# A change to a kernel

A Trainium2 kernel in raw Bass. Each change is traced through the code before it is run; then its result is given, and at the end why.

## The inputs

From the reference program:

~~~python
D_MODEL = 1024
BATCH = 1
SEQ = 256
DEPTH = 1
EPS = 1e-6
ROPE_THETA = 10000.0
Q_BLOCK = 128
A_HEADS = 8
A_HEAD_DIM = 64
A_WIDTH = A_HEADS * A_HEAD_DIM
MOBA_BLOCK = 256
MOBA_TOPK = 3
B_HEADS = 8
B_NOPE = 64
B_ROPE = 32
B_QK = B_NOPE + B_ROPE
B_V = 64
B_Q_RANK = 384
B_KV_RANK = 256
B_WIDTH = B_HEADS * B_V
D_FF = 4 * D_MODEL
IN_SPLITS = (A_WIDTH, A_WIDTH, A_WIDTH, B_Q_RANK, B_KV_RANK, B_ROPE, D_MODEL, D_MODEL)
IN_WIDTH = sum(IN_SPLITS)
kernel_name = "hybrid_gated_moba_mla_block"
_drawn_inputs = setup_inputs
def setup_inputs(seed: int = 0) -> dict:
    key = jax.random.key(seed)
    ks = jax.random.split(key, 15)
    def dense(k, fan_in, shape):
        return jax.random.normal(k, shape, jnp.float32) * fan_in ** -0.5
    def gain(k, shape):
        return 1.0 + 0.02 * jax.random.normal(k, shape, jnp.float32)
    return {
        "x": jax.random.normal(ks[0], (BATCH, SEQ, D_MODEL), jnp.float32),
        "g_mix": gain(ks[1], (DEPTH, D_MODEL)),
        "w_in": dense(ks[2], D_MODEL, (DEPTH, D_MODEL, IN_WIDTH)),
        "b_gate": 0.02 * jax.random.normal(ks[3], (DEPTH, 2, D_MODEL), jnp.float32),
        "g_cq": gain(ks[4], (DEPTH, B_Q_RANK)),
        "w_q_up": dense(ks[5], B_Q_RANK, (DEPTH, B_Q_RANK, B_HEADS * B_QK)),
        "g_ckv": gain(ks[6], (DEPTH, B_KV_RANK)),
        "w_kv_up": dense(ks[7], B_KV_RANK, (DEPTH, B_KV_RANK, B_HEADS * (B_NOPE + B_V))),
        "w_o_a": dense(ks[8], A_WIDTH, (DEPTH, A_WIDTH, D_MODEL)),
        "w_o_b": dense(ks[9], B_WIDTH, (DEPTH, B_WIDTH, D_MODEL)),
        "w_out": dense(ks[10], D_MODEL, (DEPTH, D_MODEL, D_MODEL)),
        "g_mlp": gain(ks[11], (DEPTH, D_MODEL)),
        "w_ff1": dense(ks[12], D_MODEL, (DEPTH, D_MODEL, D_FF)),
        "w_ff2": dense(ks[13], D_FF, (DEPTH, D_FF, D_MODEL)),
        "g_final": gain(ks[14], (D_MODEL,)),
    }
def setup_inputs(seed=0):
    import zlib
    import numpy as np
    out = dict(_drawn_inputs(seed))
    spreads = {}
    factors = {'g_mix': 8.0, 'b_gate': 8.0, 'g_cq': 8.0, 'g_ckv': 8.0, 'g_mlp': 9.054, 'g_final': 8.278}
    for name, (base, spread) in spreads.items():
        noise = np.random.default_rng([zlib.crc32(name.encode()), seed]).standard_normal(out[name].shape)
        drawn = base * np.exp(spread * noise) if base else spread * noise
        out[name] = jnp.asarray(drawn.astype(out[name].dtype))
    for name, factor in factors.items():
        out[name] = (out[name] * factor).astype(out[name].dtype)
    return out
~~~

## The kernel

This version passes the check below. Parts that the changes do not touch are left out, as marked.

~~~python
from contextlib import ExitStack
import numpy as np
import concourse.bass as bass
from concourse import mybir
F32 = mybir.dt.float32
F32R = mybir.dt.float32r
BF16 = mybir.dt.bfloat16
ALU = mybir.AluOpType
ACT = mybir.ActivationFunctionType
AX_X = mybir.AxisListType.X
P = 128
SEQ, D = 256, 1024
TT = SEQ // P
KT = D // P
A_HEADS, A_DIM = 8, 64
A_WIDTH = A_HEADS * A_DIM
B_HEADS, B_NOPE, B_ROPE, B_V = 8, 64, 32, 64
B_QK = B_NOPE + B_ROPE
Q_RANK, KV_RANK = 384, 256
# ... lines 20 to 23 left out
SCALE_B = float(B_QK) ** -0.5
MASKED = -3.0e38
ROOT_D = float(D) ** 0.5
QUART = 256
HALF = 512
COL_QA, COL_KA, COL_VA = 0, A_WIDTH, 2 * A_WIDTH
COL_CQ = 3 * A_WIDTH
COL_CKV = COL_CQ + Q_RANK
CKV_W = KV_RANK + B_ROPE
COL_GATE = COL_CKV + CKV_W
CQ, CKV, KA, QA, VA, QB0, QB1, KVB0, KVB1, GATE0 = range(10)
NGATE = 2 * D // HALF
CHUNKS = GATE0 + NGATE
SHAPE = {CQ: (Q_RANK, KT), CKV: (CKV_W, KT), KA: (HALF, KT), QA: (HALF, KT), VA: (HALF, KT),
         QB0: (4 * B_QK, 3), QB1: (4 * B_QK, 3), KVB0: (HALF, 2), KVB1: (HALF, 2)}
SHAPE.update({GATE0 + n: (HALF, KT) for n in range(NGATE)})
SLOTS = 4
SLOT_W = 2048
UNITS_OF = {}
# ... lines 43 to 47 left out
U_GATE = UNITS_OF[GATE0][0]
# ... lines 49 to 53 left out
AHEAD = SLOTS - 1
GROUPS = [(path, t, range(h + odd, h + (8 >> t), 2)) for path in range(2) for t in range(TT)
          for h in range(0, 8, 8 >> t) for odd in range(2)]
# ... lines 57 to 61 left out
S_BANK = 4
O_GROUP = [max(g for g in range(NG) if GROUPS[g][:2] == (path, t)) for path in range(2) for t in range(TT)]
T_BANK = (6, 4)
O_BANK = 7
QK_BANK = (7, 4, 5, 6)
# ... lines 67 to 78 stand in the diff
LEFTS = 7 * P
B11, T1, B21, B22, T3, T2, T4 = range(7)
P1, P2, P3, P4, P5, P6, P7 = 5, 2, 1, 6, 0, 3, 7
PRODUCTS = ((P1, A11, B11), (P4, A22, T4), (P7, S3, T3), (P5, S1, T1), (P2, A12, B21), (P6, S2, T2), (P3, S4, B22))
FAST = FF_CHUNKS - 1
def rope_tables(dim):
    half = dim // 2
    inv = np.power(np.float32(ROPE_THETA), -np.arange(half, dtype=np.float32) / np.float32(half))
    ang = np.arange(SEQ, dtype=np.float32)[:, None] * inv.astype(np.float32)[None, :]
# ... lines 88 to 91 left out
def hybrid_block(nc, x, g_mix, w_in, b_gate, g_cq, w_q_up, g_ckv, w_kv_up, w_o_a, w_o_b, w_out,
# ... lines 93 to 101 left out
    with ExitStack() as ctx:
        def sb(name, shape, dt):
            return ctx.enter_context(nc.sbuf_tensor(name, shape, dt))
        def sem(name):
            return ctx.enter_context(nc.semaphore(name))
        raw = sb("raw", [P, SLOTS, SLOT_W], F32)
        whi = sb("whi", [P, SLOTS, SLOT_W], F32R)
        wlo = sb("wlo", [P, SLOTS, SLOT_W], F32R)
        xs = sb("xs", [P, TT, D], F32)
        xT_hi = sb("xT_hi", [P, KT, SEQ], F32R)
        xT_lo = sb("xT_lo", [P, KT, SEQ], F32R)
        lat_hi = sb("lat_hi", [P, 8, SEQ], F32R)
        lat_lo = sb("lat_lo", [P, 8, SEQ], F32R)
        qkT_b = sb("qkT_b", [P, 2, 8, SEQ], F32)
        rows = sb("rows", [P, 4, HALF], F32)
        prob = sb("prob", [P, 4, HALF], F32)
        k_rope = sb("k_rope", [P, TT, B_ROPE], F32)
        k_tmp = sb("k_tmp", [P, 2, B_ROPE], F32)
        tab_a = sb("tab_a", [P, 2, TT, A_DIM], F32)
        tab_b = sb("tab_b", [P, 2, TT, B_ROPE], F32)
        ident = sb("ident", [P, P], F32)
# ... lines 123 to 135 left out
        with ExitStack() as mixer:
            gates = mixer.enter_context(nc.sbuf_tensor("gates", [P, TT, 2 * D], F32))
            v_a = mixer.enter_context(nc.sbuf_tensor("v_a", [P, TT, A_WIDTH], F32))
            v_b = mixer.enter_context(nc.sbuf_tensor("v_b", [P, TT, B_HEADS * B_V], F32))
            qkT_a = mixer.enter_context(nc.sbuf_tensor("qkT_a", [P, 2, 4, SEQ], F32))
# ... lines 141 to 144 left out
        ps = ctx.enter_context(nc.psum_tensor("ps", [P, 8, HALF], F32))
        N_MIX, N_CQ, N_CKV, N_MLP, N_FIN = 0, 2, 4, 6, 8
        R_QA, R_QB = 10, 12
        SSQ_MLP, SSQ_FIN = 6, 10
        cq_rows = gates[:, 1, 0:TT * Q_RANK].rearrange("p (t n) -> p t n", t=TT)
        ckv_rows = gates[:, 1, TT * Q_RANK:TT * (Q_RANK + KV_RANK)].rearrange("p (t n) -> p t n", t=TT)
        g_mlp_row = qkT_b[:, 1, 0:4, :].rearrange("p a b -> p (a b)")
        g_fin_row = qkT_b[:, 1, 4:8, :].rearrange("p a b -> p (a b)")
# ... lines 153 to 158 left out
        left_raw = [rows[:, 2 * p:2 * p + 2, :].rearrange("p a b -> p (a b)") for p in range(2)]
        p1_copy, v_sum, q_sum = t3_raw[:, 0, :], t3_raw[:, 1, :], t24_raw[:, 0, :]
        final_rows = qkT_b[:, 0, :, :].rearrange("p (t a) b -> p t (a b)", t=TT)
# ... lines 162 to 165 left out
        gcol_ready = sem("gcol_ready")
        warm_ready = sem("warm_ready")
        tab_landed = sem("tab_landed")
        bias_landed = sem("bias_landed")
        grow_landed = sem("grow_landed")
        k_landed = [sem(f"k_landed{k}") for k in range(3)]
        k_high = sem("k_high")
        k_low = sem("k_low")
        first_landed = sem("first_landed")
        raw_landed = [sem(f"raw_landed{s}") for s in range(SLOTS)]
        out_stored = sem("out_stored")
        zeroed = sem("zeroed")
        const_ready = sem("const_ready")
        whi_ready = sem("whi_ready")
# ... lines 180 to 182 left out
        x_turned = sem("x_turned")
        xT_hi_done = sem("xT_hi_done")
        xT_lo_done = sem("xT_lo_done")
# ... lines 186 to 192 left out
        latT_hi = sem("latT_hi")
        latT_lo = sem("latT_lo")
        rope_part = sem("rope_part")
# ... lines 196 to 201 stand in the diff
        masked = sem("masked")
        max_ready = sem("max_ready")
        p_ready = sem("p_ready")
# ... lines 205 to 279 left out
        def bcast(ap, n):
            return ap.unsqueeze(1).broadcast_to([P, n, ap.shape[-1]])
        def unit_source(u):
            for c in range(CHUNKS):
                first, n, kts = UNITS_OF[c]
                if first <= u < first + n:
# ... lines 286 to 288 left out
                    if c in (KVB0, KVB1):
                        return w_kv_v[:, :, (c - KVB0) * w:(c - KVB0 + 1) * w]
                    col = {CQ: COL_CQ, CKV: COL_CKV, KA: COL_KA, QA: COL_QA, VA: COL_VA}.get(
                        c, COL_GATE + (c - GATE0) * HALF)
                    return w_in_v[:, k0:k0 + kts, col:col + w]
# ... lines 294 to 305 left out
        def _(sp):
            def load_unit(u):
                s, src = u % SLOTS, unit_source(u)
                dst = raw[:, s, 0:unit_width(u)].rearrange("p (k n) -> p k n", k=src.shape[1])
                if u >= SLOTS:
                    sp.wait_ge(wlo_ready, 2 * (u - SLOTS) + 2)
                sp.dma_start(dst, src).then_inc(raw_landed[s], 16)
            def load_first(u, k0, k1, landed):
                src = unit_source(u)
                dst = raw[:, u, 0:unit_width(u)].rearrange("p (k n) -> p k n", k=src.shape[1])
                sp.dma_start(dst[:, k0:k1, :], src[:, k0:k1, :]).then_inc(landed, 16)
            def load_x(t):
                sp.dma_start(xs[:, t, :], x_v[:, t, :]).then_inc(x_landed[t], 16)
            def ff_slot(j):
                return raw[:, (U_FF + j) % SLOTS, :]
# ... lines 321 to 331 left out
            def load_w2(c, p):
                if c == 1:
                    sp.wait_ge(wlo_ready, 2 * (U_FF + 2 + p) + 2)
                elif c > 1:
                    sp.wait_ge(w2_lo, 4 * (2 * (c - 2) + p) + 4)
                sp.dma_start(ff_slot(2 + p).rearrange("p (f n) -> p f n", f=2),
                             w2_rows(c, p)).then_inc(raw_landed[(U_FF + 2 + p) % SLOTS], 16)
                if 1 <= c < FAST:
                    sp.dma_start(t3_raw[:, p, :], w2_rows(c, p)[:, 0, HALF:D]).then_inc(t3_landed[p], 16)
# ... lines 341 to 349 stand in the diff
                load_unit(u)
            for p in range(2):
                sp.wait_ge(wlo_ready, 2 * (U_FF + p - SLOTS) + 2)
# ... lines 353 to 370 left out
            for n in range(2):
                cols = slice(HALF + n * QUART, HALF + (n + 1) * QUART)
# ... lines 373 to 377 left out
        def _(pool):
            pool.memset(ident[:, :], 0.0).then_inc(zeroed, 1)
# ... lines 380 to 383 left out
            for m in (ident, ident_h):
# ... lines 385 to 395 left out
            def inverse_root(src, dst, w, width, rest=EPS):
                pool.tensor_scalar(var[:, dst:dst + w], src, 1.0 / width, rest, ALU.mult,
# ... lines 398 to 400 left out
                pool.tensor_tensor(rstd[:, dst:dst + w], var[:, dst:dst + w], neg_half[:, 0:w],
# ... lines 402 to 404 left out
            def scaled(src, dst, factor):
                pool.tensor_scalar(rstd[:, dst:dst + TT], rstd[:, src:src + TT], factor, None,
# ... lines 407 to 423 left out
            def sum_blocks(c, p):
# ... lines 425 to 427 left out
                pool.dma_start(raw[:, s, HALF:2 * HALF], rows_of[:, 0, 0:HALF], accum_op=ALU.add)\
# ... lines 429 to 457 left out
        def _(act):
            def copy(dst, src, scale=1.0):
                return nc.scalar.activation(dst, src, ACT.Copy, scale=scale)
            def high(u, h):
                s, w = u % SLOTS, unit_width(u) // 2
                if u == 1:
                    act.wait_ge((first_landed, raw_landed[1])[h], 16)
                elif h == 0:
                    act.wait_ge(raw_landed[s], 16 * (u // SLOTS + 1))
                    if u >= SLOTS:
                        act.wait_ge(*used(u - SLOTS))
                copy(whi[:, s, h * w:(h + 1) * w], raw[:, s, h * w:(h + 1) * w]).then_inc(whi_ready, 1)
            def high_unit(u):
                high(u, 0)
                high(u, 1)
            def squares(src, n, col, junk):
                nc.scalar.activation(junk, src, ACT.Square, accum_out=ssq[:, col:col + 1]).then_inc(ssq_done, 1)
# ... lines 475 to 477 left out
            def qkT_copy(e):
                act.wait_ge(qk_turned, e + 1)
                bank = QK_BANK[e % 4]
                src = ps[:, bank, :].rearrange("p (b s) -> p b s", b=4)
# ... lines 482 to 496 stand in the diff
                    h = 4 * (c - KVB0)
                    copy(v_b[:, t, h * B_V:(h + 4) * B_V].rearrange("p (h n) -> p h n", h=4),
                         src[:, :, B_NOPE:B_NOPE + B_V], r)
                else:
# ... lines 501 to 507 stand in the diff
            act.dma_start(grow[:, :], g_mix[0].rearrange("(k p) -> k p", p=P)).then_inc(gmix_landed, 16)
            act.wait_ge(zeroed, 4)
            nc.scalar.activation(rrow[:, 0, 0:TT], neg_half[:, :], ACT.Exp)
            act.wait_ge(gains_turned, 1)
# ... lines 512 to 547 stand in the diff
                squares(xs[:, t, :], D, N_MIX + t, rows[:, 2 * t:2 * t + 2, :].rearrange("p a b -> p (a b)"))
                high_unit(2 + t)
            high_unit(4)
            act.wait_ge(rstd_done, RSTD_MIX)
            for t in range(TT):
                copy(cq_rows[:, t, :], chunk(CQ, t), rstd[:, N_MIX + t:N_MIX + t + 1]).then_inc(lat_rows, 1)
            act.wait_ge(lat_rows, 2)
            for t in range(TT):
                squares(cq_rows[:, t, :], Q_RANK, N_CQ + t, prob[:, 2 + t, 0:Q_RANK])
            high_unit(5)
            high_unit(6)
            for t in range(TT):
                copy(ckv_rows[:, t, :], chunk(CKV, t)[:, 0:KV_RANK],
# ... lines 561 to 566 left out
            copy(gcol[:, KT:KT + 5], ps[:, GLAT_BANK, 0:5]).then_inc(gcol_ready, 1)
            act.wait_ge(gcol_ready, 2)
            for k in range(5):
                if k % 2 == 0:
                    act.wait_ge(latT, k // 2 + 1)
                copy(lat_hi[:, k, :], ps[:, 4 + k // 2, (k % 2) * SEQ:(k % 2 + 1) * SEQ],
                     gcol[:, KT + k:KT + k + 1]).then_inc(latT_hi, 1)
            high_unit(8)
            high_unit(9)
# ... lines 576 to 581 stand in the diff
            qkT_copy(3)
            for t in range(TT):
                copy(v_a[:, t, :], chunk(VA, t), rstd[:, N_MIX + t:N_MIX + t + 1]).then_inc(act_read, 1)
# ... lines 585 to 589 left out
            qkT_copy(4)
            qkT_copy(5)
            up_both(KVB0)
            high_unit(16)
            qkT_copy(6)
            qkT_copy(7)
            def exps(g):
# ... lines 597 to 601 left out
                for i, h in enumerate(heads):
                    cols = slice(i * keys, (i + 1) * keys)
# ... lines 604 to 613 left out
            def oT_high(j):
                path, t = divmod(j, 2)
                act.wait_ge(pv_done, O_GROUP[j] + 1)
                copy(oT_hi[:, path, :, t * P:(t + 1) * P],
                     ps[:, O_BANK, :].rearrange("p (b s) -> p b s", b=4)).then_inc(oT_hi_done, 1)
            def pT_copy(g):
                act.wait_ge(p_turned, g + 1)
                if g >= 2:
                    act.wait_ge(pv_done, g - 1)
                copy(prob[:, 2 + g % 2, :], ps[:, T_BANK[g % 2], :]).then_inc(pT_ready, 1)
# ... lines 624 to 631 stand in the diff
                if 2 * pair - 1 in O_GROUP:
                    oT_high(O_GROUP.index(2 * pair - 1))
                exps(2 * pair)
                exps(2 * pair + 1)
                high(U_GATE + AHEAD + 1 + pair, 0)
                pT_copy(2 * pair)
                pT_copy(2 * pair + 1)
                high(U_GATE + AHEAD + 1 + pair, 1)
                if pair in (2, 4):
                    tanh_rows(pair // 2 - 1)
            oT_high(3)
            tanh_rows(NGATE - 2)
            high_unit(U_GATE + AHEAD + 1 + PAIRS)
            tanh_rows(NGATE - 1)
            def turned_high(j, done, ready, t, half, scale=1.0):
                act.wait_ge(done, j + 1)
                copy(xT_hi[:, 4 * half:4 * half + 4, t * P:(t + 1) * P],
# ... lines 649 to 658 left out
            def res_squares(i, done, col):
                act.wait_ge(done, i + 1)
                t, n = divmod(i, 2)
                squares(xs[:, t, n * HALF:(n + 1) * HALF], HALF, col + i, prob[:, i, :])
            res_squares(0, res_done, SSQ_MLP)
            res_squares(1, res_done, SSQ_MLP)
            high(30, 0)
            turned_high(0, h_turned, hT_hi, 0, 0)
            turned_high(1, h_turned, hT_hi, 0, 1)
            high(30, 1)
            high(31, 0)
            res_squares(2, res_done, SSQ_MLP)
            high(31, 1)
# ... lines 672 to 682 left out
            def high_w1(c, p):
                s, w = ff_landed(c, p), SLOT_W // 2
                act.wait_ge(u_done, c * 2 + p - 1)
                for h in range(2):
                    copy(whi[:, s, h * w:(h + 1) * w], raw[:, s, h * w:(h + 1) * w]).then_inc(w1_hi, 1)
            def high_blocks(c, p):
                s, w = ff_landed(c, 2 + p), SLOT_W // 2
                act.wait_ge(w2_used, c * 2 + p - 1)
                copy(whi[:, s, w:], raw[:, s, w:]).then_inc(w2_hi, 1)
                act.wait_ge(t1_summed[p], c * 16)
                copy(whi[:, s, 0:w], raw[:, s, 0:w]).then_inc(w2_hi, 1)
            def high_t24(c, p):
                act.wait_ge(t24_ready, c * 2 + p - 1)
                copy(t24_hi[p], t24_raw[:, :, :].rearrange("p a b -> p (a b)")).then_inc(w2_hi, 1)
            def high_t3(c, p):
                act.wait_ge(t3_summed[p], c * 16)
                copy(t3_hi[p], t3_raw[:, p, :]).then_inc(w2_hi, 1)
            def high_last(p):
                s, w = ff_landed(FAST, 2 + p), SLOT_W // 2
                act.wait_ge(w2_used, FAST * 2 + p - 1)
                for h in range(2):
                    copy(whi[:, s, h * w:(h + 1) * w], raw[:, s, h * w:(h + 1) * w]).then_inc(last_hi, 1)
            def relu_square(c, p):
# ... lines 706 to 708 left out
                nc.scalar.activation(rows[:, 2 * p + 1, :], prob[:, p, :], ACT.Square).then_inc(u_sq, 1)
            def lefts_high(c, p):
                act.wait_ge(w2_used, c * 2 + p - 1)
                act.wait_ge(s_part, c * 6 + 3 * p - 3)
                copy(left_hi_of[p][:, 0:LEFTS], left_raw[p][:, 0:LEFTS]).then_inc(left_hi, 1)
            def u_high(p):
                act.wait_ge(u_sq, FAST * 2 + p + 1)
                act.wait_ge(w2_used, FAST * 2 + p - 1)
                copy(left_hi_of[p][:, HALF:], left_raw[p][:, HALF:]).then_inc(uT_hi_done, 1)
# ... lines 718 to 741 left out
            copy(lat_hi[:, 0:4, 0:P], ps[:, 6, :].rearrange("p (b s) -> p b s", b=4)).then_inc(uT_hi_done, 1)
# ... lines 743 to 747 left out
            copy(lat_hi[:, 0:4, P:2 * P], ps[:, 7, :].rearrange("p (b s) -> p b s", b=4)).then_inc(uT_hi_done, 1)
# ... lines 749 to 759 left out
            copy(p1_copy, ps[:, P1, :]).then_inc(p1_read, 1)
# ... lines 761 to 786 left out
        def _(dve):
            def low(u, h):
                s, w = u % SLOTS, unit_width(u) // 2
                dve.wait_ge(whi_ready, 2 * u + h + 1)
                nc.vector.tensor_tensor(wlo[:, s, h * w:(h + 1) * w], raw[:, s, h * w:(h + 1) * w],
                                        whi[:, s, h * w:(h + 1) * w].bitcast(F32),
                                        ALU.subtract).then_inc(wlo_ready, 1)
            def low_unit(u):
                low(u, 0)
                low(u, 1)
# ... lines 797 to 800 left out
            def rotate(src, dst, tab, t, r, heads, dim, tmp_a, tmp_b, done, before):
# ... lines 802 to 807 left out
                cos, sin = bcast(tab[:, 0, t, :], heads), bcast(tab[:, 1, t, :], heads)
                nc.vector.scalar_tensor_tensor(out=a, in0=src, scalar=r, in1=cos, op0=ALU.mult, op1=ALU.mult)
                nc.vector.scalar_tensor_tensor(out=b[:, :, 0:half], in0=src[:, :, half:dim], scalar=r,
                                               in1=sin[:, :, 0:half], op0=ALU.mult, op1=ALU.mult)
                nc.vector.scalar_tensor_tensor(out=b[:, :, half:dim], in0=src[:, :, 0:half], scalar=r,
# ... lines 813 to 816 left out
                nc.vector.tensor_tensor(dst, a, b, ALU.add).then_inc(done, 1)
            def rotate_a(c):
                for t in range(TT):
                    src = chunk(c, t).rearrange("p (h n) -> p h n", h=A_HEADS)
                    col = (N_MIX if c == KA else R_QA) + t
                    slot = 2 * (c - KA) + t
                    rotate(src, rows[:, slot, :].rearrange("p (h n) -> p h n", h=A_HEADS), tab_a, t,
                           rstd[:, col:col + 1], A_HEADS, A_DIM, prob[:, 0, :],
                           prob[:, 1, :], rows_dve, slot)
            def rotate_qb(c):
                for t in range(TT):
                    src = chunk(c, t).rearrange("p (h n) -> p h n", h=4)[:, :, B_NOPE:B_QK]
                    slot = 2 * (c - QB0) + t
                    dve.wait_ge(rows_act, slot + 1)
# ... lines 831 to 873 stand in the diff
            low(1, 1)
            x_low_both(6)
            x_low_both(7)
            for u in range(2, 7):
                low_unit(u)
            dve.wait_ge(tab_landed, 32)
            dve.wait_ge(rstd_done, RSTD_MIX)
            for t in range(TT):
                dve.wait_ge(lat_rows, 3 + t)
                rotate(chunk(CKV, t)[:, KV_RANK:CKV_W].rearrange("p (h n) -> p h n", h=1),
                       k_rope[:, t:t + 1, :], tab_b, t, rstd[:, N_MIX + t:N_MIX + t + 1], 1, B_ROPE,
                       k_tmp[:, 0, :], k_tmp[:, 1, :], krope_done, t)
            low_unit(7)
            dve.wait_ge(gcol_ready, 2)
            for k in range(5):
                dve.wait_ge(latT_hi, min(k // 2 * 2 + 2, 5))
                nc.vector.scalar_tensor_tensor(out=lat_lo[:, k, :],
                                               in0=ps[:, 4 + k // 2, (k % 2) * SEQ:(k % 2 + 1) * SEQ],
                                               scalar=gcol[:, KT + k:KT + k + 1],
                                               in1=lat_hi[:, k, :].bitcast(F32),
                                               op0=ALU.mult, op1=ALU.subtract).then_inc(latT_lo, 1)
            low_unit(8)
            rotate_a(KA)
            low_unit(9)
            low_unit(10)
            dve.wait_ge(rstd_done, RSTD_QA)
            rotate_a(QA)
            low_unit(11)
            low_unit(12)
            low_unit(13)
            dve.wait_ge(rstd_done, RSTD_QB)
            rotate_qb(QB0)
            low_unit(14)
# ... lines 907 to 913 stand in the diff
                keys, n = P * (t + 1), len(heads)
                src = ps[:, S_BANK + g % 2, :].rearrange("p (h k) -> p h k", h=n)
                diag = src[:, :, t * P:keys]
                dve.wait_ge(scored, g // 2 + 1)
                nc.vector.tensor_tensor(diag, diag, bcast(causal[:, :], n), ALU.add).then_inc(masked, 1)
                dve.wait_ge(masked, g + 1)
                nc.vector.tensor_reduce(negmax[:, g, 0:n], src, AX_X, ALU.max, negate=True).then_inc(max_ready, 1)
            def p_scale(g):
                path, t, heads = GROUPS[g]
                keys, n = P * (t + 1), len(heads)
                of = slice(heads[0], heads[-1] + 1, 2)
# ... lines 925 to 929 left out
                nc.vector.tensor_tensor(p, p, r.unsqueeze(2).broadcast_to([P, n, keys]),
# ... lines 931 to 938 left out
            def gate_rows(q):
                for t in range(TT):
                    g = gates[:, t, q * HALF:(q + 1) * HALF]
# ... lines 942 to 949 stand in the diff
                if 2 * pair - 1 in O_GROUP:
                    oT_low(O_GROUP.index(2 * pair - 1))
                p_scale(2 * pair)
                p_scale(2 * pair + 1)
                if pair % 2 == 1:
# ... lines 955 to 960 stand in the diff
            gate_rows(NGATE - 1)
            def gated(i):
                t, n = divmod(i, 2)
# ... lines 964 to 975 left out
                nc.vector.tensor_tensor(rows[:, i, :], prob[:, 0, :], prob[:, 1, :], ALU.add)\
                    .then_inc(m_rows, 1)
            def turned_low(j, hi_done, ready, t, half, scale):
                dve.wait_ge(hi_done, j + 1)
                nc.vector.scalar_tensor_tensor(out=xT_lo[:, 4 * half:4 * half + 4, t * P:(t + 1) * P],
                                               in0=ps[:, 4 + j, :].rearrange("p (b s) -> p b s", b=4),
                                               scalar=scale,
                                               in1=xT_hi[:, 4 * half:4 * half + 4, t * P:(t + 1) * P].bitcast(F32),
                                               op0=ALU.mult, op1=ALU.subtract).then_inc(ready, 1)
            low_unit(25)
# ... lines 986 to 990 left out
            low_unit(26)
            low_unit(27)
            gated(3)
            turned_low(2, mT_hi, mT_lo, 1, 0, 0.5)
            low_unit(28)
            low_unit(29)
# ... lines 997 to 1002 left out
            def h_norm(t):
# ... lines 1004 to 1007 left out
                nc.vector.scalar_tensor_tensor(out=rows[:, 2 * t:2 * t + 2, :].rearrange("p a b -> p (a b)"),
# ... lines 1009 to 1016 left out
            low(30, 0)
# ... lines 1018 to 1205 left out
            for n in range(2):
                cols = slice(HALF + n * QUART, HALF + (n + 1) * QUART)
# ... lines 1208 to 1211 left out
        def _(pe):
            def product(dst, a_hi, a_lo, b_hi, b_lo, start, stop):
                nc.tensor.matmul(dst, a_hi, b_hi, start=start, stop=False)
                nc.tensor.matmul(dst, a_hi, b_lo, start=False, stop=False)
                return nc.tensor.matmul(dst, a_lo, b_hi, start=False, stop=stop)
            def turn(bank, srcs, width, done):
                for b, src in enumerate(srcs):
                    m = nc.tensor.transpose(ps[0:width, bank, b * P:(b + 1) * P], src, ident[:, :])
                m.then_inc(done, 1)
            def blocks(ap, w=P):
                return [ap[:, b * w:(b + 1) * w] for b in range(4)]
            def proj(c, k, row_blocks=range(TT)):
# ... lines 1224 to 1228 left out
                elif k % kts == 0:
                    pe.wait_ge(wlo_ready, 2 * u + (1 if kts % 2 == 0 else 2))
                elif kts % 2 == 0 and k % kts == kts // 2:
# ... lines 1232 to 1236 left out
                up = QB0 <= c <= KVB1
                a_hi, a_lo, k0 = (lat_hi, lat_lo, 0 if c < KVB0 else 3) if up else (xT_hi, xT_lo, 0)
                for t in row_blocks:
                    m = product(ps[:, 2 * (c % 2) + t, 0:w],
                                a_hi[:, k0 + k, t * P:(t + 1) * P], a_lo[:, k0 + k, t * P:(t + 1) * P],
                                whi[:, u % SLOTS, k % kts * w:(k % kts + 1) * w],
# ... lines 1243 to 1247 left out
                    m.then_inc(chunk_half, 1)
            def proj_all(c, start=0, end=None):
                for k in range(start, SHAPE[c][1] if end is None else end):
# ... lines 1251 to 1260 stand in the diff
            def turn_latents():
                pe.wait_ge(lat_rows, 4)
                tiles = [cq_rows[:, :, k * P:(k + 1) * P] for k in range(3)] + \
                        [ckv_rows[:, :, k * P:(k + 1) * P] for k in range(2)]
                turn(4, [tiles[k][:, t, :] for k in (0, 1) for t in range(TT)], P, latT)
                turn(5, [tiles[k][:, t, :] for k in (2, 3) for t in range(TT)], P, latT)
                turn(6, [tiles[k][:, t, :] for k in (4,) for t in range(TT)], P, latT)
            pe.wait_ge(warm_ready, 1)
            for _ in range(WARM_UP):
# ... lines 1270 to 1278 stand in the diff
                    for t in range(TT):
# ... lines 1280 to 1286 stand in the diff
            nc.tensor.transpose(ps[:, G_BANK, 0:KT], grow[:, :], ident[0:KT, 0:KT]).then_inc(gains_turned, 1)
            pe.wait_ge(x_landed[0], 16)
            for k in range(4):
# ... lines 1290 to 1311 stand in the diff
            pe.wait_ge(glat_landed, 32)
            nc.tensor.transpose(ps[:, GLAT_BANK, 0:5], grow_lat[:, :], ident[0:5, 0:5]).then_inc(gains_turned, 1)
            turn_latents()
            proj_all(KA, 6)
            proj_all(QA, 0, 6)
# ... lines 1317 to 1322 stand in the diff
            turn_qk(2)
            turn_qk(3)
            proj_all(VA, 6)
# ... lines 1326 to 1329 left out
            proj_all(KVB0)
            turn_qk(6)
            turn_qk(7)
            proj_all(KVB1)
            def scores(pair):
                path, t, _ = GROUPS[2 * pair]
                keys = P * (t + 1)
                heads = [h for both in zip(GROUPS[2 * pair][2], GROUPS[2 * pair + 1][2]) for h in both]
                if pair == 0:
                    pe.wait_ge(qkT_ready, 11)
                else:
                    pe.wait_ge(pT_ready, 2 * pair)
                if pair == NG // 4:
                    pe.wait_ge(qkT_ready, 12)
                for i, h in enumerate(heads):
                    dst = ps[:, S_BANK + i % 2, i // 2 * keys:(i // 2 + 1) * keys]
# ... lines 1346 to 1348 left out
                    else:
                        q, k = (qkT_b[0:B_QK, w, h, :] for w in range(2))
                    m = nc.tensor.matmul(dst, q[:, t * P:(t + 1) * P], k[:, 0:keys], start=True, stop=True)
                m.then_inc(scored, 1)
            def turn_p(g):
                pe.wait_ge(p_scaled, g + 1)
                if g == 0:
                    pe.wait_ge(qkT_ready, 12)
                elif g % 2 == 0:
                    pe.wait_ge(pT_ready, g - 1)
                turn(T_BANK[g % 2], blocks(prob[:, g % 2, :]), P, p_turned)
            def values(pair):
                path, t, _ = GROUPS[2 * pair]
                pe.wait_ge(pT_ready, 2 * pair + 2)
                if pair == 0:
                    pe.wait_ge(act_read, 2)
                if pair == PAIRS // 2:
                    pe.wait_ge(rows_act, 8)
                if 2 * pair - 1 in O_GROUP:
                    pe.wait_ge(oT_lo_done, O_GROUP.index(2 * pair - 1) + 1)
                v = (v_a, v_b)[path]
                for i in range(len(GROUPS[2 * pair][2])):
                    for kb in range(t + 1):
                        for g in (2 * pair, 2 * pair + 1):
# ... lines 1373 to 1378 left out
            for slot in range(NGATE * KT):
                if slot in (1, 2):
                    turn_qk(6 + 2 * slot)
# ... lines 1382 to 1467 left out
            def mlp_out_last(t, p, n):
# ... lines 1469 to 1471 left out
                for part in range(1 + halves):
                    for f in range(2):
                        w = slice(f * D + n * HALF, f * D + (n + 1) * HALF)
                        bank, cols = ROW_BANK[2 * t + n], slice(0, HALF)
                        if halves:
                            w = slice(w.start + part * QUART, w.start + (part + 1) * QUART)
                            bank, cols = (bank, U_BANK)[part], slice(0, QUART)
# ... lines 1479 to 1489 left out
            def mlp_products(c, p, first=False, end=False):
# ... lines 1491 to 1493 left out
                for bank, a, b in PRODUCTS:
                    if first and bank in ROW_BANK:
                        pe.wait_ge(rows0_read, ROW_BANK.index(bank) + 1)
# ... lines 1497 to 1586 left out
~~~

## The check

Each version is built for the chip and then run in the instruction-level simulator with its race detector on. The run must end, and the outputs must be finite and agree with the reference within bounds. A version can fail by a data race, a semaphore race, a deadlock, NaN or inf, wrong values, a read of memory that it has not written, or a refusal by the build. The simulator fills memory that was never written with NaN and refuses most reads of bytes that still belong to an earlier tile.

## Change 1, to the kernel above

~~~diff
--- before.py
+++ after.py
@@ -67,12 +67,13 @@
 Y_BANK = (2, 0, 2, 0)
 RSTD_COLS = 24
 WARM_UP = 29
-REWARM = 12
-G_BANK = 3
+REWARM = 8
+G_BANK = 1
 GLAT_BANK = 7
 TURNED = tuple((t, k) for t in range(TT) for k in range(4))
-LOWERED = ((0, 0), (0, 1), (1, 0), (1, 1), (0, 2), (1, 2), (0, 3), (1, 3))
-X_BANK = {(0, 0): 4, (0, 1): 5, (1, 0): 6, (1, 1): 7, (0, 2): 2, (0, 3): 2, (1, 2): 3, (1, 3): 3}
+X_BANK = {(0, 0): 4, (0, 1): 5, (0, 2): 2, (0, 3): 3, (1, 0): 6, (1, 1): 7, (1, 2): 4, (1, 3): 4}
+X_COL = {(1, 3): P}
+BOTH_BANK = {4: 5, 6: 2}
 ROW_BANK = (2, 3, 0, 1)
 U_BANK = 4
 S3, S1, S2, S4, A11, A12, A22, A21 = range(8)
@@ -196,6 +197,8 @@
         rows_dve = sem("rows_dve")
         rows_act = sem("rows_act")
         krope_done = sem("krope_done")
+        krope_turned = sem("krope_turned")
+        krope_spread = sem("krope_spread")
         qk_turned = sem("qk_turned")
         qkT_ready = sem("qkT_ready")
         scored = sem("scored")
@@ -341,9 +344,9 @@
             load_x(0)
             load_first(0, 0, 1, k_landed[0])
             load_first(0, 1, 2, k_landed[1])
-            load_x(1)
             load_first(0, 2, 3, k_landed[2])
             load_first(0, 3, 4, raw_landed[0])
+            load_x(1)
             load_first(1, 0, 2, first_landed)
             load_first(1, 2, 4, raw_landed[1])
             for u in range(2, U_FF):
@@ -482,15 +485,22 @@
                 if e < 4:
                     which, t = 1 - e // 2, e % 2
                     copy(qkT_a[:, which, :, t * P:(t + 1) * P], src).then_inc(qkT_ready, 1)
+                elif e < 8:
+                    c, t = (e - 4) // 2, e % 2
+                    copy(qkT_b[0:B_QK, 0, 4 * c:4 * c + 4, t * P:(t + 1) * P],
+                         src[0:B_QK, :, :]).then_inc(qkT_ready, 1)
                 else:
-                    which, c, t = (e - 4) // 4, (e - 4) % 4 // 2, e % 2
-                    copy(qkT_b[0:B_QK, which, 4 * c:4 * c + 4, t * P:(t + 1) * P],
-                         src[0:B_QK, :, :]).then_inc(qkT_ready, 1)
+                    c, t = (e - 8) // 2, e % 2
+                    for odd in range(2):
+                        m = copy(qkT_b[0:B_NOPE, 1, 4 * c + odd:4 * c + 4:2, t * P:(t + 1) * P],
+                                 src[odd * B_NOPE:(odd + 1) * B_NOPE, 0:2, :])
+                    m.then_inc(qkT_ready, 1)
             def up_rows(c, t):
                 src = chunk(c, t).rearrange("p (h n) -> p h n", h=4)
                 slot = 2 * ((c - QB0) % 2) + t
-                dst = rows[:, slot, 0:4 * B_QK].rearrange("p (h n) -> p h n", h=4)
+                dst = rows[:, slot, 0:4 * B_QK].rearrange("p (h n) -> p h n", h=4)[:, :, 0:B_NOPE]
                 if c >= KVB0:
+                    dst = rows[:, slot, 0:4 * B_NOPE].rearrange("p (h n) -> p h n", h=4)
                     act.wait_ge(qk_turned, 4 + 2 * (c - KVB0) + t + 1)
                     act.wait_ge(rstd_done, RSTD_CKV)
                     r = rstd[:, N_CKV + t:N_CKV + t + 1]
@@ -501,7 +511,7 @@
                     act.wait_ge(qk_turned, 2 * (c - QB0) + t + 1)
                     act.wait_ge(rstd_done, RSTD_QB)
                     r = rstd[:, R_QB + t:R_QB + t + 1]
-                copy(dst[:, :, 0:B_NOPE], src[:, :, 0:B_NOPE], r).then_inc(rows_act, 1)
+                copy(dst, src[:, :, 0:B_NOPE], r).then_inc(rows_act, 1)
             def up_both(c):
                 up_rows(c, 0)
                 up_rows(c, 1)
@@ -512,36 +522,30 @@
             copy(gcol[:, 0:KT], ps[:, G_BANK, 0:KT]).then_inc(gcol_ready, 1)
             act.wait_ge(gcol_ready, 1)
             def x_high(t, k):
-                act.wait_ge(x_turned, TURNED.index((t, k if k < 2 else 3)) + 1)
-                col = k // 2 * (k % 2) * P
+                act.wait_ge(x_turned, TURNED.index((t, 3 if t and k == 2 else k)) + 1)
+                col = X_COL.get((t, k), 0)
                 copy(xT_hi[:, k, t * P:(t + 1) * P], ps[:, X_BANK[t, k], col:col + P],
                      gcol[:, k:k + 1]).then_inc(xT_hi_done, 1)
             def x_high_both(k):
                 act.wait_ge(x_turned, len(TURNED) + k // 2 - 1)
-                copy(xT_hi[:, k, :], ps[:, 2 + k // 2, k % 2 * SEQ:(k % 2 + 1) * SEQ],
+                copy(xT_hi[:, k, :], ps[:, BOTH_BANK[k // 2 * 2], k % 2 * SEQ:(k % 2 + 1) * SEQ],
                      gcol[:, k:k + 1]).then_inc(xT_hi_done, 1)
             def first_high(k):
                 w = slice(k * Q_RANK, (k + 1) * Q_RANK)
                 act.wait_ge((k_landed + [raw_landed[0]])[k], 16)
                 copy(whi[:, 0, w], raw[:, 0, w]).then_inc(k_high if k < 2 else whi_ready, 1)
             x_high(0, 0)
-            first_high(0)
-            x_high(0, 1)
-            first_high(1)
-            x_high(0, 2)
-            x_high(0, 3)
-            x_high(1, 0)
-            x_high(1, 1)
-            first_high(2)
-            x_high(1, 2)
-            x_high(1, 3)
-            first_high(3)
+            for k in range(1, 4):
+                x_high(0, k)
+                first_high(k)
+            for k in range(4):
+                x_high(1, k)
+            high(1, 0)
             x_high_both(4)
             x_high_both(5)
-            high(1, 0)
+            high(1, 1)
             x_high_both(6)
             x_high_both(7)
-            high(1, 1)
             for t in range(TT):
                 act.wait_ge(x_landed[t], 16)
             for t in range(TT):
@@ -576,6 +580,11 @@
             high_unit(10)
             qkT_copy(0)
             qkT_copy(1)
+            act.wait_ge(krope_turned, 1)
+            for t in range(TT):
+                copy(qkT_b[B_NOPE:B_QK, 1, :, t * P:(t + 1) * P],
+                     ps[0:B_ROPE, QK_BANK[2], t * P:(t + 1) * P]
+                     .unsqueeze(1).broadcast_to([B_ROPE, B_HEADS, P])).then_inc(krope_spread, 1)
             high_unit(11)
             high_unit(12)
             qkT_copy(2)
@@ -624,8 +633,8 @@
             up_both(KVB1)
             qkT_copy(8)
             qkT_copy(9)
+            qkT_copy(10)
             high(U_GATE + AHEAD, 0)
-            qkT_copy(10)
             qkT_copy(11)
             high(U_GATE + AHEAD, 1)
             for pair in range(PAIRS):
@@ -831,43 +840,34 @@
                     dst = rows[:, slot, 0:4 * B_QK].rearrange("p (h n) -> p h n", h=4)[:, :, B_NOPE:B_QK]
                     rotate(src, dst, tab_b, t, rstd[:, R_QB + t:R_QB + t + 1], 4, B_ROPE,
                            prob[:, 0, 0:4 * B_ROPE], prob[:, 1, 0:4 * B_ROPE], rows_dve, 4 + slot)
-            def spread_kb(c):
-                for t in range(TT):
-                    slot = 2 * (c - KVB0) + t
-                    dve.wait_ge(qk_turned, 4 + slot + 1)
-                    dst = rows[:, slot, 0:4 * B_QK].rearrange("p (h n) -> p h n", h=4)[:, :, B_NOPE:B_QK]
-                    nc.vector.tensor_copy(dst, bcast(k_rope[:, t, :], 4)).then_inc(rows_dve, 1)
             nc.vector.memset(warm[:, :], 0.0).then_inc(warm_ready, 1)
-            dve.wait_ge(gcol_ready, 1)
             def split_low(k, rows_of, src, hi_done):
                 dve.wait_ge(xT_hi_done, hi_done)
                 nc.vector.scalar_tensor_tensor(out=xT_lo[:, k, rows_of], in0=src, scalar=gcol[:, k:k + 1],
                                                in1=xT_hi[:, k, rows_of].bitcast(F32),
                                                op0=ALU.mult, op1=ALU.subtract).then_inc(xT_lo_done, 1)
             def x_low(t, k):
-                col = k // 2 * (k % 2) * P
+                col = X_COL.get((t, k), 0)
                 split_low(k, slice(t * P, (t + 1) * P), ps[:, X_BANK[t, k], col:col + P],
-                          TURNED.index((t, k if k < 2 else 3)) + 1)
+                          TURNED.index((t, 3 if t and k == 2 else k)) + 1)
             def x_low_both(k):
-                split_low(k, slice(0, SEQ), ps[:, 2 + k // 2, k % 2 * SEQ:(k % 2 + 1) * SEQ],
+                split_low(k, slice(0, SEQ), ps[:, BOTH_BANK[k // 2 * 2], k % 2 * SEQ:(k % 2 + 1) * SEQ],
                           len(TURNED) + k // 2 * 2 - 2)
             def first_low(k):
                 w = slice(k * Q_RANK, (k + 1) * Q_RANK)
                 dve.wait_ge(k_high if k < 2 else whi_ready, k % 2 + 1)
                 nc.vector.tensor_tensor(wlo[:, 0, w], raw[:, 0, w], whi[:, 0, w].bitcast(F32),
                                         ALU.subtract).then_inc(k_low if k < 2 else wlo_ready, 1)
+            dve.wait_ge(k_landed[0], 16)
+            nc.vector.tensor_copy(whi[:, 0, 0:Q_RANK], raw[:, 0, 0:Q_RANK]).then_inc(k_high, 1)
+            first_low(0)
+            dve.wait_ge(gcol_ready, 1)
             x_low(0, 0)
-            first_low(0)
-            x_low(0, 1)
-            first_low(1)
-            x_low(1, 0)
-            x_low(1, 1)
-            first_low(2)
-            x_low(0, 2)
-            x_low(1, 2)
-            first_low(3)
-            x_low(0, 3)
-            x_low(1, 3)
+            for k in range(1, 4):
+                x_low(0, k)
+                first_low(k)
+            for k in range(4):
+                x_low(1, k)
             low(1, 0)
             x_low_both(4)
             x_low_both(5)
@@ -907,7 +907,6 @@
             rotate_qb(QB1)
             low_unit(15)
             dve.wait_ge(krope_done, 2)
-            spread_kb(KVB0)
             low_unit(16)
             def row_max(g):
                 path, t, heads = GROUPS[g]
@@ -942,8 +941,7 @@
                     nc.vector.scalar_tensor_tensor(out=g, in0=chunk(GATE0 + q, t),
                                                    scalar=rstd[:, N_MIX + t:N_MIX + t + 1], in1=g,
                                                    op0=ALU.mult, op1=ALU.add).then_inc(gate_lin, 1)
-            spread_kb(KVB1)
-            low_unit(U_GATE + AHEAD)
+            low(U_GATE + AHEAD, 0)
             for pair in range(PAIRS):
                 row_max(2 * pair)
                 row_max(2 * pair + 1)
@@ -955,6 +953,8 @@
                     if pair == 1:
                         dve.wait_ge(bias_landed, 32)
                     gate_rows(pair // 2)
+                if pair == 0:
+                    low(U_GATE + AHEAD, 1)
                 low_unit(U_GATE + AHEAD + 1 + pair)
             oT_low(3)
             low_unit(U_GATE + AHEAD + 1 + PAIRS)
@@ -1251,10 +1251,16 @@
                     proj(c, k)
             def turn_qk(e):
                 slot = e % 4
-                pe.wait_ge(rows_dve, e + 1)
+                if e == 2:
+                    pe.wait_ge(krope_spread, TT)
+                if e < 8:
+                    pe.wait_ge(rows_dve, e + 1)
                 if e >= 4:
                     pe.wait_ge(rows_act, e - 4 + 1)
                     pe.wait_ge(qkT_ready, e - 3)
+                if e >= 8:
+                    turn(QK_BANK[e % 4], blocks(rows[:, slot, :])[0:2], P, qk_turned)
+                elif e >= 4:
                     turn(QK_BANK[e % 4], blocks(rows[:, slot, 0:4 * B_QK], B_QK), B_QK, qk_turned)
                 else:
                     turn(QK_BANK[e % 4], blocks(rows[:, slot, :]), P, qk_turned)
@@ -1270,9 +1276,9 @@
                 nc.tensor.matmul(ps[:, 0, 0:P], warm[:, :], warm[:, :], start=True, stop=True)
             def turn_x(t, k):
                 if k < 4:
-                    bank, col = X_BANK[t, k], k // 2 * (k % 2) * P
+                    bank, col = X_BANK[t, k], X_COL.get((t, k), 0)
                 else:
-                    bank, col = 2 + k // 2, k % 2 * SEQ + t * P
+                    bank, col = BOTH_BANK[k // 2 * 2], k % 2 * SEQ + t * P
                 return nc.tensor.transpose(ps[:, bank, col:col + P], xs[:, t, k * P:(k + 1) * P], ident[:, :])
             def turn_both(k0):
                 for k in (k0, k0 + 1):
@@ -1280,7 +1286,7 @@
                         m = turn_x(t, k)
                 m.then_inc(x_turned, 1)
             def first_rows(t, k):
-                pe.wait_ge(xT_lo_done, LOWERED.index((t, k)) + 1)
+                pe.wait_ge(xT_lo_done, TURNED.index((t, k)) + 1)
                 proj(CQ, k, (t,))
             pe.wait_ge(const_ready, 3)
             pe.wait_ge(gmix_landed, 16)
@@ -1290,22 +1296,20 @@
                 turn_x(0, k).then_inc(x_turned, 1)
             for _ in range(REWARM):
                 nc.tensor.matmul(ps[:, 0, 0:P], warm[:, :], warm[:, :], start=True, stop=True)
-            first_rows(0, 0)
+            for k in range(3):
+                first_rows(0, k)
             pe.wait_ge(x_landed[1], 16)
-            pe.wait_ge(gcol_ready, 1)
             for k in range(4):
                 turn_x(1, k).then_inc(x_turned, 1)
-            first_rows(0, 1)
+            first_rows(0, 3)
+            turn_both(4)
             first_rows(1, 0)
-            turn_both(4)
             first_rows(1, 1)
-            first_rows(0, 2)
+            turn_both(6)
             first_rows(1, 2)
-            turn_both(6)
-            first_rows(0, 3)
             first_rows(1, 3)
             for k in range(4, KT):
-                pe.wait_ge(xT_lo_done, len(LOWERED) + k - 3)
+                pe.wait_ge(xT_lo_done, len(TURNED) + k - 3)
                 proj(CQ, k)
             proj_all(CKV)
             proj_all(KA, 0, 6)
@@ -1317,6 +1321,11 @@
             pe.wait_ge(latT_lo, 2)
             turn_qk(0)
             turn_qk(1)
+            pe.wait_ge(latT_lo, 4)
+            pe.wait_ge(krope_done, 2)
+            for t in range(TT):
+                m = nc.tensor.transpose(ps[0:B_ROPE, QK_BANK[2], t * P:(t + 1) * P], k_rope[:, t, :], ident[:, :])
+            m.then_inc(krope_turned, 1)
             proj_all(QA, 6)
             proj_all(VA, 0, 6)
             pe.wait_ge(latT_lo, 5)
~~~

### Trace

1. The diff, hunk by hunk.
 - Constants: `REWARM` 8, `G_BANK` 1, a new `X_BANK`, `X_COL`, `BOTH_BANK`; `LOWERED` is dropped.
 - New semaphores `krope_turned` and `krope_spread`.
 - SP: `load_x(1)` moves after unit 0's four pieces.
 - `qkT_copy`: for e of 8 to 11 it copies two 64-partition halves into `qkT_b[0:B_NOPE, 1]`.
 - `up_rows`: KVB rows are packed 64 wide.
 - ACT: the x and weight order changes; `first_high(0)` leaves ACT.
 - ACT: new `krope_spread` copies from bank `QK_BANK[2]` to `qkT_b[64:96, 1]`.
 - ACT: `qkT_copy(10)` comes before `high(U_GATE + AHEAD, 0)`.
 - DVE: `spread_kb` is gone; a `tensor_copy` into `whi` increments `k_high`; the x_low order changes.
 - DVE: `low(U_GATE + AHEAD, 1)` moves into pair 0.
 - PE: `turn_qk` waits, `turn_x` banks, the order of first rows, the `k_rope` transposes.

2. Gains in bank 1. CQ is chunk 0, so its row blocks go to banks 0 and 1. ACT reads the gains with `copy(gcol[:, 0:KT], ps[:, G_BANK, 0:KT])`. PE's `pe.wait_ge(gcol_ready, 1)` is removed. Could `first_rows(1, 0)` write bank 1 during that read? Before it PE passes `pe.wait_ge(xT_lo_done, 1)`, whose increment comes from DVE after `dve.wait_ge(gcol_ready, 1)`. The order holds. The warm matmuls use bank 0 only.

3. X banks. The first four transposes go to banks 4, 5, 2, 3. Then (1,0) and (1,1) go to 6 and 7, and (1,2), (1,3) to bank 4 at columns 0 and 128. Bank 4 still held (0,0); PE has passed `first_rows(0, 2)`, which waits `xT_lo_done` 3, so both readers of (0,0) are finished. Reading (1,2) while PE writes (1,3) into the same bank would collide, but `TURNED.index((t, 3 if t and k == 2 else k)) + 1` gives 8 for both. DVE's x_low(1,2) waits `xT_hi_done` 8, so ACT has left bank 4 too.

4. `turn_both(4)` writes bank 5, last holding (0,1); `first_rows(0, 3)` waits `xT_lo_done` 4. `turn_both(6)` writes bank 2, last holding (0,2), lowered by count 3. `x_high_both(4)` waits 8+2-1 = 9, `x_high_both(6)` 10; `x_low_both` waits 10 and 12, once ACT has read both halves. CKV uses banks 2 and 3 after PE has waited up to 8+7-3 = 12. Low order now equals `TURNED`, so the counts agree.

5. Unit 0's first piece. DVE now issues:
 `dve.wait_ge(k_landed[0], 16)`
 `nc.vector.tensor_copy(whi[:, 0, 0:Q_RANK], raw[:, 0, 0:Q_RANK]).then_inc(k_high, 1)`
 `first_low(0)`, which waits `k_high` at `k % 2 + 1` = 1 and reads `whi[:, 0, 0:384]`.
 ACT issues `first_high(1)`, whose copy does `.then_inc(k_high if k < 2 else whi_ready, 1)`, so it increments `k_high` too. Before the change ACT made both increments in its own order. Now two engines increment one semaphore, and the first waiter asks only for 1.

6. Does anything order ACT's increment after DVE's copy or DVE's wait? ACT's chain to `first_high(1)` is `zeroed` 4, `gains_turned`, its own `gcol_ready`, `x_turned` 1 and 2, then `k_landed[1]`. `x_turned` comes from PE transposes, which wait `const_ready`, `gmix_landed`, `warm_ready` and `x_landed[0]`; among the printed lines DVE contributes only `warm_ready`, from the memset before its copy. PE's `first_rows(0, 0)` does depend on DVE's later work, yet turn_x(0, 0..3) precede it. `k_landed[1]` is filled by a different DMA from `k_landed[0]`. Piece 1 may land and be copied by ACT while DVE's copy of piece 0 runs.

7. Consequence. `k_high` can reach 1 through ACT's increment, and `first_low(0)`'s wait then passes without DVE's copy having completed. Being on one engine does not save it: the Trainium skill's "VectorE: DVE Perf Modes" warns that a same-engine read after write without a semaphore sees stale data. The wait can be met by two different increments, and ACT's increment is unordered with it. `first_low(1)` waits 2, the total of both, which is sound. `whi_ready` stays with ACT alone at this point: k = 2 gives 1, k = 3 gives 2, `high(1, 0)` gives 3.

8. `k_rope` transposes. The destination is `ps[0:32, 5, 0:256]`; bank 5 held latents 2 and 3, released by `pe.wait_ge(latT_lo, 4)`. `krope_done` 2 covers the source. ACT reads after `krope_turned` 1 and writes partitions 64 to 95 of `qkT_b`, eight heads by 128, start 64; source and destination shapes are [32, 8, 128]. `turn_qk(2)` reuses bank 5 after `krope_spread` 2. For a cycle: ACT's wait needs turn_qk(1), which needs `rows_dve` 2 from rotate_a(KA); that follows only `low_unit(8)` and earlier work, and ACT's `high_unit(8)` to `high_unit(10)` precede the wait. No cycle appears.

9. KVB turns. Rows 0:256 make two 128-column blocks; block b holds heads 2b and 2b+1 at partitions 0 and 64. `4 * c + odd:4 * c + 4:2` gives heads odd and odd+2 for c = 0, matching blocks 0 and 1. One increment on the second copy stands for both on ACT's FIFO queue. `rows_dve` now ends at 8; turn_qk skips that wait for e of 8 or more, and no printed line waits for 9 to 12. `rows_act` still reaches 8, which `values` needs.

10. Later order. `low(U_GATE + AHEAD, 1)` now follows p_scale of pair 0. PE needs that half near gate slots 14 and 15; where `scores(0)` sits among the slots is left out. `low_unit(U_GATE + AHEAD + 1)`, needed from slot 16, already sat behind the same p_scale, which makes a cycle unlikely but not excluded.

11. Weighing. Banks, counts and the rope path close. The fault that stands is `k_high`: DVE and ACT both increment it, and `first_low(0)` waits for 1 with nothing ordering ACT's increment after that wait. It arises in the first weight unit, before any other doubtful place. In a typical run DVE is first and the values would be right, so the forecast is a report by the race detector of a semaphore race rather than wrong numbers.

Verdict before the run: it fails with a semaphore race (chance of passing: 20 in 100).

### Result

The version failed with a semaphore race.

~~~text
SemaphoreRace: Activation (I-330) increments semaphore 113:k_high from 1 to 2 and is not ordered after DVE (I-945)'s wait for it >= 1, which can be met by DVE (I-943) (incremented it to 1) and also by this update: on hardware the wait may pass after either.
~~~

## Trying a fix

Steps 5 to 7 found this. I-943 is DVE's new tensor_copy, I-945 `first_low(0)`'s wait for `k_high` 1, and I-330 ACT's increment in `first_high(1)`. ACT's increment must follow DVE's; a wait in `first_high` supplies that and keeps the copy on DVE.

~~~diff
--- before.py
+++ after.py
@@ -534,4 +534,6 @@
                 w = slice(k * Q_RANK, (k + 1) * Q_RANK)
                 act.wait_ge((k_landed + [raw_landed[0]])[k], 16)
+                if k == 1:
+                    act.wait_ge(k_high, 1)
                 copy(whi[:, 0, w], raw[:, 0, w]).then_inc(k_high if k < 2 else whi_ready, 1)
             x_high(0, 0)
~~~

ACT's increment now follows the one that `first_low(0)` counts, so only DVE's copy can bring `k_high` to 1; `first_low(1)` still needs both. The new wait closes no cycle: the copy needs only `k_landed[0]` and the memset before it. The remaining risk is a second fault hidden behind the early stop, most likely in the later order around `low(U_GATE + AHEAD, 1)` or a left-out wait on `rows_dve`. Both look unlikely, so a pass is expected. Chance of passing: 82 in 100.

The patched version passed the check.

The run bears out the cause: with ACT's increment behind DVE's, the report is gone and no other fault showed; it was not run on a chip. The patch removes the race but adds more order than needed: ACT's copy of piece 1, and all ACT work after it, now waits for DVE's copy of piece 0. That gives up their overlap; a semaphore for each piece would keep it.

## Why change 1 failed

For a wait for at least a count, an increment that it did not count is safe if ordered after the wait or after the increments that it counted; ACT's was ordered after neither. Before the change ACT made both increments in its own order, and its queue is strict FIFO, so value 1 could mean only piece 0.

A run on a chip could give wrong values: if ACT's increment comes first, `first_low(0)` may read `whi` before all of the copy's writes have landed. That is inferred from the rule in step 7; neither version was run on a chip.

The trace in hindsight. The verdict before the run was right. Steps 5 to 7 decided it: two engines on one semaphore, a wait below the total, and no chain that orders the other engine's increment.

Recounted: `TURNED` has 8 entries, so `x_high_both` waits 9 and 10, `x_low_both` 10 and 12, and CKV follows a wait for 12.

Step 10 rested on left-out lines for where `scores(0)` sits among the gate slots; since the patched version passed with that code unchanged, the doubt is settled for the simulator. Its pass also showed no fault in the bank and rope paths of steps 2 to 4, 8 and 9, though no run tested those hunks alone.

To carry over. When one of several increments of a semaphore moves to another engine, check every wait below the total: a count that identified a producer through one engine's order no longer does, unless the other engine's increment is ordered after the wait or after the increments that the wait counts.
